# A change to a kernel

A Trainium2 kernel in raw Bass. Each change is traced through the code before it is run; then its result is given, and at the end why.

## The inputs

From the reference program:

~~~python
D_MODEL = 1024
BATCH = 1
SEQ = 256
DEPTH = 2
GRID_W = 64
CTX_LEN = 256
HEAD_DIM = 64
N_SLOTS = D_MODEL // HEAD_DIM
CONV_CH = D_MODEL // 2
CONV_W = 3
NA_HEADS = N_SLOTS // 2
NA_ROWS = 8
NA_COLS = 16
SWA_HEADS = N_SLOTS // 2
SWA_KV_HEADS = max(1, SWA_HEADS // 4)
SWA_WINDOW = 128
BLOCK = 128
DIFF_HEADS = N_SLOTS // 4
D_FF = 256 * math.ceil(8 * D_MODEL / 3 / 256)
N_EXPERTS = 8
TOP_K = 2
D_FF_EXPERT = D_FF // 2
ROPE_THETA = 10000.0
EPS = 1e-6
NEG = -1e30
N_EVEN = (DEPTH + 1) // 2
N_ODD = DEPTH // 2
NA_W = NA_HEADS * HEAD_DIM
EV_Q = 3 * CONV_CH + NA_W
EV_KV = 2 * NA_W
EV_OUT = CONV_CH + NA_W
C_Q = SWA_HEADS * HEAD_DIM
C_KV = SWA_KV_HEADS * HEAD_DIM
D_QK = DIFF_HEADS * 2 * HEAD_DIM
D_V = DIFF_HEADS * 2 * HEAD_DIM
OD_Q = C_Q + D_QK
OD_KV = 2 * C_KV + D_QK + D_V
OD_OUT = C_Q + D_V
NORM_EPS = 1e-6
D_FF_2 = 2816
CONV_CH_2 = 1024
CONV_WIDTH = 31
SSM_D_INNER = 1024
SSM_HEAD_DIM = 64
SSM_HEADS = SSM_D_INNER // SSM_HEAD_DIM
SSM_GROUPS = 2
def setup_inputs(seed=0):
    out = dict(first_inputs(seed))
    for name, value in second_inputs(seed + 1).items():
        if name != "x":
            out[name + "_2"] = value
    return out
def setup_inputs(seed=0):
    import zlib
    import numpy as np
    out = dict(_drawn_inputs(seed))
    spreads = {}
    factors = {'ev_q_g': 8.0,
     'ev_k_g': 8.0,
     'ev_rpb': 8.0,
     'od_cq_g': 8.0,
     'od_ck_g': 8.0,
     'od_sink': 8.0,
     'od_dq_g': 6.592,
     'od_dk_g': 3.808,
     'od_lam_q1': 2.892,
     'od_lam_k2': 4.086,
     'od_subln_g': 3.364,
     'conv_dw_b_2': 2.708,
     'conv_ln_b_2': 5.211,
     'ssm_conv_b_2': 3.173}
    for name, (base, spread) in spreads.items():
        noise = np.random.default_rng([zlib.crc32(name.encode()), seed]).standard_normal(out[name].shape)
        drawn = base * np.exp(spread * noise) if base else spread * noise
        out[name] = jnp.asarray(drawn.astype(out[name].dtype))
    for name, factor in factors.items():
        out[name] = (out[name] * factor).astype(out[name].dtype)
    return out
~~~

## The kernel

This version passes the check below. Parts that the changes do not touch are left out, as marked.

~~~python
from contextlib import ExitStack
import concourse.bass as bass
from concourse import mybir
import numpy as np
F32 = mybir.dt.float32
F32R = mybir.dt.float32r
ACT = mybir.ActivationFunctionType
ALU = mybir.AluOpType
AX = mybir.AxisListType
P = 128
TOK = 256
NT = TOK // P
# ... lines 13 to 51 left out
        self.eng, self.sem, self.plan, self.key, self.n = eng, sem, plan, key, 0
# ... lines 53 to 66 left out
    after = (i[:, None] > i[None, :]) * 1.0
# ... lines 68 to 73 left out
    before = np.broadcast_to((e[None, :] < e[:, None]).reshape(1, -1) * 1.0, (P, EXPERTS * EXPERTS))
# ... lines 75 to 97 left out
def program(nc, a, out, plan):
# ... lines 99 to 102 left out
    def sem(name):
        if name not in sems:
            sems[name] = ctx.enter_context(nc.semaphore(name))
        return sems[name]
# ... lines 107 to 120 left out
    ident, upto, after = kb[:, 0:P], kb[:, P:2 * P], kb[:, 2 * P:3 * P]
    pick_lat, pick_ctx = kb[:, 3 * P:4 * P], kb[:, 4 * P:5 * P]
    before = kb[:, 5 * P:5 * P + 64]
# ... lines 124 to 282 left out
    class Use:
        def __init__(self, eng):
            self.eng, self.r = eng, Count()
            self.needs = {}
            self.tiles_out = 0
        def tile_by_tile(self, xh, xl, k0, kt, n, banks, start, stop, mark=False):
            cut = 1 if kt == 2 else 2
            for t, bank in enumerate(banks):
                need = self.needs.pop((t, k0), None)
# ... lines 292 to 310 left out
        def unit(self, xh, xl, k0, kt, n, banks, start, stop):
            if (0, k0) in self.needs:
                return self.tile_by_tile(xh, xl, k0, kt, n, banks, start, stop)
            cut = 1 if kt == 2 else 2
            for j, (b0, b1) in enumerate(((0, cut), (cut, kt))):
                s = (2 * self.r.n + j) % 4
                self.eng.wait_ge(sem("w_lo"), twice(self.r, j + 1))
                need = self.needs.pop(k0 + b0, None)
# ... lines 319 to 343 left out
    PER_PAIR = 4
# ... lines 345 to 348 left out
    def load_ffn(ld, w1, w3, w2, f):
# ... lines 350 to 355 left out
        if f == FF:
            with ld.eng.Fori(1, full) as i:
                turns = Turns(i - 1, full - 1, [(ld.r, PER_PAIR)])
# ... lines 359 to 362 left out
                turns.end()
# ... lines 364 to 470 left out
    class FfnDve(Ffn):
# ... lines 472 to 500 left out
        def down(self, f, post=None):
            ws = widths(f)
            last = len(spans(f // P)) - 1
            for c, banks in enumerate((O, U)):
# ... lines 505 to 511 left out
                for n, _ in enumerate(spans(f // P)):
                    if post and c and n == last:
                        def both():
                            done_()
                            self.eng.sem_inc(sem("y_done"), 1)
# ... lines 517 to 527 left out
    def dense(side, post=None, roots=None):
# ... lines 529 to 535 left out
        with side.eng.Fori(1, full) as i:
            turns = Turns(i - 1, full - 1, side.counts(PER_PAIR, 1, 0))
            side.pair(*((N, N) if pe else (N, N, (i - 1) * 4)))
            turns.end()
# ... lines 540 to 551 left out
        def after(self, *names):
            for name in names:
                if plan["dry"]:
                    continue
                key, n = old[name]
                self.eng.wait_ge(sem(f"{key}_done"), n)
# ... lines 558 to 564 left out
    def project_pe(e, s, xs, cols_, tag, extra=None, order=None, by_tile=False):
        for i, c in enumerate(blocks(cols_, order)):
            n = min(N, cols_ - c)
            if e.outs.n >= 3:
                e.eng.wait_ge(sem("out_done"), e.outs.n - 2)
# ... lines 570 to 582 left out
    def project_act(e, s, k, cols_, to, extra=None, post=None, order=None, scale=None, roots=None):
        for i, c in enumerate(blocks(cols_, order)):
            n = min(N, cols_ - c)
            banks = (G, U, O)[e.outs.n % 3]
            def take():
                if post:
                    post(c // N, banks)
                    e.eng.sem_inc(sem("out_done"), 1)
# ... lines 591 to 596 left out
                ins.then_inc(sem("out_done"), 1)
            for u in range(k // P // 4):
                if post and c + N >= cols_ and u == k // P // 4 - 1:
                    s.last(lambda done: post(1, banks, done))
                    e.eng.sem_inc(sem("out_done"), 1)
# ... lines 602 to 676 left out
    def norm_pe(e, tag, *deps):
        banks = norm_banks(e, "first" if tag == "in_e0" else tag[:3] == "in_")
        e.after(*deps)
        for t in range(NT):
            e.after(f"{tag}:xn{t}")
            for b in range(4):
                for k in range(2):
                    c = k * TOK + t * P
                    kk = 2 * b + k
                    ins = nc.tensor.transpose(banks[b][:, c:c + P], tmp[:, t, kk * P:kk * P + P], ident)
                if t == NT - 1:
                    e.put(ins, f"{tag}:xT{b}")
# ... lines 689 to 693 left out
    def raw_pe(e, s, tag, of, posted):
# ... lines 695 to 707 left out
        s.needs[(0, 0)] = lambda: e.after(f"{tag}:x00")
        s.needs[(1, 0)] = second_tile
        s.needs[(0, 4)] = lambda: e.after(f"{tag}:x01")
        s.needs[(1, 4)] = lambda: e.after(f"{tag}:x11")
# ... lines 712 to 755 left out
    def follow(e, s, tag, pairs=4):
        for b in range(pairs):
            s.needs[2 * b] = lambda b=b: e.after(f"{tag}:x{b}")
# ... lines 759 to 834 left out
    def resid_half_dve(e, hh, tag, outs, c):
        e.after(tag + ":gate")
        e.eng.wait_ge(sem("out_done"), outs + c + 1)
# ... lines 838 to 845 left out
    def resid_dve(e, hh, tag, outs=None, banks=GATES):
        e.after(tag + ":gate")
        if outs is not None:
            e.eng.wait_ge(sem("out_done"), outs)
# ... lines 850 to 924 left out
    def mod_chunk_pe(e, s):
        if e.outs.n >= 3:
            e.eng.wait_ge(sem("out_done"), e.outs.n - 2)
        bank = (G, U, O)[e.outs.n % 3][0]
# ... lines 929 to 938 left out
    def mod_pe(e, s, l, ffn):
        e.after("spad")
        e.eng.wait_ge(sem("y_done"), ffn.ys.n)
        for c in EARLY:
# ... lines 943 to 946 left out
            else:
                e.eng.wait_ge(sem("out_done"), e.outs.n - 1)
                column_products(psum[3], mr, (c - 1,))
            if c == 1:
                e.after("params")
                norm_pe(e, "in_e0")
        e.eng.wait_ge(sem("out_done"), e.outs.n)
        e.put(column_products(psum[3], mr, (3,)), f"mod{l}:cols")
    def late_pe(e, s, l, st):
        def turn_():
            e.eng.wait_ge(sem("out_done"), e.outs.n - 1)
# ... lines 958 to 960 left out
    def mod_chunk_act(e, s, c):
        bank = (G, U, O)[e.outs.n % 3][0]
# ... lines 963 to 966 left out
        def take():
            nc.scalar.activation(to, bank[0:4, :], ACT.Copy).then_inc(sem("out_done"), 1)
# ... lines 969 to 983 left out
    def mod_columns_dve(e, i, gain, cols_, name, bank=None):
# ... lines 985 to 1172 left out
        both = p_e[:, st, t, 1536:2560].rearrange("p (a h d) -> p a h d", a=2, d=HD)
# ... lines 1174 to 1190 left out
    def even_ctx_dve(e, i, outs):
        if i < NT:
            if i == 0:
                e.eng.wait_ge(sem("out_done"), outs)
# ... lines 1195 to 1210 left out
    def even_lat_act(e, i, outs):
# ... lines 1212 to 1217 left out
        if i in (6, 7):
            if i == 6:
                e.eng.wait_ge(sem("out_done"), outs + 3)
            even_squares_act(e, 0, i - 6)
    def even_ctx_act(e, i, outs):
        if i == 4:
            even_q_out(e, 0, T)
        if i == 6:
            e.eng.wait_ge(sem("out_done"), outs + 3)
# ... lines 1227 to 1243 left out
    def even_ctx_pe(e, i):
# ... lines 1245 to 1257 left out
        if i == 4:
            e.after("convT0", "qk_e:1")
            e.put(turn_pairs(T, rows_(1), 2048), "kT_ps1")
            e.eng.wait_ge(sem("out_done"), e.outs.n - 1)
# ... lines 1262 to 1319 left out
    def heads_out_pe(e, tag, rows_=lambda t: tmp[:, t, :]):
        e.after(tag + ":o")
        for b in range(4):
            for t in range(NT):
                c = (b % 2) * TOK + t * P
                ins = nc.tensor.transpose(psum[6 + b // 2][:, c:c + P], rows_(t)[:, b * P:b * P + P], ident)
        e.put(ins, tag + ":oT_ps")
# ... lines 1327 to 1417 left out
    def odd_q_act(e, i, outs):
# ... lines 1419 to 1423 left out
        if i == 4:
            e.eng.wait_ge(sem("out_done"), outs + 2)
            for t in range(NT):
                e.put(nc.scalar.activation(sq[:, t, 0:OQ], pl[:, t, 0:OQ], ACT.Square), f"sq_q{t}")
    def odd_q_dve(e, s, i, outs):
# ... lines 1429 to 1433 left out
        if i == 4:
            e.after("odd tables")
            e.eng.wait_ge(sem("out_done"), outs + 2)
# ... lines 1437 to 1445 left out
    def odd_k_act(e, i, outs):
        if i == 0:
            e.eng.wait_ge(sem("out_done"), outs)
# ... lines 1449 to 1454 left out
        if i == 4:
            e.eng.wait_ge(sem("out_done"), outs + 2)
# ... lines 1457 to 1512 left out
    def odd_k_pe(e):
        e.eng.wait_ge(sem("out_done"), e.outs.n)
# ... lines 1515 to 1563 left out
    def diff_out_dve(e, base):
# ... lines 1565 to 1583 left out
        for t in range(NT):
            e.link(nc.vector.tensor_tensor(heads(tmp[:, t, 0:N]), heads(tmp[:, t, 0:N]),
                                           over(ss[:, t * 4:t * 4 + 4], 4, P), ALU.mult), "att_d:o")
# ... lines 1587 to 1938 left out
                return
            sums(0, c, banks)
            e.after(f"{tag}:y{c}")
            sums(1, c, banks)
        return post
    def post_dve(e, tag, i):
        def scaled(t, c, banks):
            return nc.vector.tensor_tensor(y[:, t, c * N:c * N + N], banks[t][:, :], gates[:, i % 2, c * N:c * N + N],
                                           ALU.mult)
        def post(c, banks, done=None):
            if done:
                e.after(f"{tag}:sum01")
                e.link(scaled(0, c, banks))
                resid2_dve(e, tag, 0, 0)
                resid2_dve(e, tag, 0, 1)
                e.after(f"{tag}:sum11")
                e.link(scaled(1, c, banks))
                done()
                resid2_dve(e, tag, 1, 0)
                return None
            e.after(f"{tag}:gain")
            e.put(scaled(1, c, banks), f"{tag}:y{c}")
            e.after(f"{tag}:sum0{c}")
            return scaled(0, c, banks)
        return post
    def resid2_dve(e, tag, t, half):
        if half == 0:
            e.after(f"{tag}:root{t}")
        part = slice(half * N, half * N + N)
        e.link(nc.vector.scalar_tensor_tensor(out=h[:, t, part], in0=y[:, t, part], scalar=ss[:, t:t + 1],
                                              in1=h[:, t, part], op0=ALU.mult, op1=ALU.add),
               (f"{tag}:h{t}{half}", tag + ":h"))
    def resid2_pool(e, tag, i, l, s_, dep, factor):
        if dep:
            e.after(dep)
        row = gates[:, i % 2, :]
        side_load(e, row, a["norm_g_2"][l, s_:s_ + 1, :].broadcast_to([P, D]), f"post{i % 2}")
        loaded(e, f"post{i % 2}", i // 2 + 1)
        e.link(nc.gpsimd.tensor_scalar(row, row, factor, None, ALU.mult), f"{tag}:gain")
        for t in range(NT):
            e.after(f"{tag}:sum{t}0")
            e.link(nc.gpsimd.tensor_scalar(ss[:, 84 + 2 * t:85 + 2 * t], ss[:, 84 + 2 * t:85 + 2 * t], EPS, None, ALU.add))
        for t in range(NT):
            e.after(f"{tag}:sum{t}1")
            s_ = ss[:, t:t + 1]
            e.link(nc.gpsimd.tensor_tensor(s_, ss[:, 84 + 2 * t:85 + 2 * t], ss[:, 85 + 2 * t:86 + 2 * t], ALU.add))
            e.link(nc.gpsimd.tensor_tensor(s_, s_, mhalf[:, 0:1], ALU.pow), f"{tag}:root{t}")
    def ffn2_weights(l, f):
        w = a["ffn_w1_2"][l, f]
        return w[:, 0:FF], w[:, FF:2 * FF], a["ffn_w2_2"][l, f]
    p_h, hpad, hid, xhead, headhi, headlo, mu, rstd = (
        R_H[n] for n in ("p", "pad", "hid", "xhead", "headhi", "headlo", "mu", "rstd"))
    flat3 = lambda ap: ap.rearrange("p k t -> p (k t)")
    def conf_pool(e, dep):
        e.after(dep)
        side_load(e, xhead[:, :, :], a["hyb_w_in_2"][0, :, HYB - SSM_H:HYB].rearrange("(k p) e -> p k e", p=P), "xhead")
        e.link(nc.gpsimd.memset(hpad[:, :, 0:TAPS - 1], 0.0), "hpad zero")
        for i, name in enumerate(("ssm_dt_bias_2", "ssm_a_log_2", "ssm_d_2")):
            side_load(e, srow2[:, i, :], a[name].broadcast_to([P, SSM_H]), "ssm_rows")
        e.link(nc.gpsimd.memset(gpad[:, :, 0:3], 0.0), "gpad zero")
    DVE_TILES, PE_TILES = ((0, 1), (2, 3, 4)), range(5, KD)
    HY_ORDER = [c * N for c in (2, 3, 0, 1, 6, 7, 8, 4, 5)]
    TAPS_BESIDE = 6
    diagonals = [t_[:, :, :].rearrange("p t d -> p (t d)").rearrange("p (j c) -> p j c", c=P) for t_ in (y, tmp)]
    def diagonal_tap(k, j):
        if k % 2:
            return p_h[:, j // 16, j % 16 * P:j % 16 * P + P]
        return diagonals[j // 16][:, j % 16, :]
    def tap_column(k, j):
        return cols[:, 2, j * KD + k:j * KD + k + 1] if j < 16 else \
            cols[:, 3, (j - 16) * KD + k:(j - 16) * KD + k + 1]
    def diagonal_act(e, k, taps):
        for j in taps:
            ins = nc.scalar.activation(diagonal_tap(k, j), ident, ACT.Copy, scale=tap_column(k, j))
        e.put(ins, f"taps{k}")
    TAPS_A_STEP = 4
    def first_taps(i):
        k, at = (PE_TILES[1], i) if i < 8 else (PE_TILES[0], i - 10)
        return [(k, j) for j in range(TAPS_A_STEP * at, TAPS_A_STEP * at + TAPS_A_STEP) if 0 <= j < TAPS]
    def early_conv_act(e, i, outs):
        if i in (4, 5):
            e.eng.wait_ge(sem("out_done"), outs + 2)
            e.link(nc.scalar.activation(p_h[:, i - 4, D:2 * D], p_h[:, i - 4, D:2 * D], ACT.Sigmoid), f"sigmoid{i - 4}")
        if i in (8, 10):
            e.after("hpad zero")
            for b in (i - 8, i - 7):
                e.after(f"gluT{b}")
                e.link(nc.scalar.activation(hpad[:, 2 * b:2 * b + 2, TAPS - 1:TAPS - 1 + TOK],
                                            T[b % 2][:, :].rearrange("p (k t) -> p k t", k=2), ACT.Copy), f"hpad{b}")
        if i == 0:
            e.after("in_h:x")
        for k, j in first_taps(i):
            diagonal_act(e, k, (j,))
    def early_conv_pe(e, i):
        if i == 0:
            head_pe(e)
        if i in (3, 4):
            half = i - 3
            e.after(f"glu{half}")
            e.after(*(("hpad0", "hpad1") if half else ("head taken",)))
            for b in (2 * half, 2 * half + 1):
                for k in range(2):
                    for t in range(NT):
                        c, kk = k * TOK + t * P, 2 * b + k
                        ins = nc.tensor.transpose(T[b % 2][:, c:c + P], p_h[:, t, kk * P:kk * P + P], ident)
                e.put(ins, f"gluT{b}")
    def diagonals_pe(e):
        for k in PE_TILES:
            i = k - PE_TILES[0]
            e.after(f"hpad{k // 2}")
            to = psum[6 + i // 2][:, (i % 2) * TOK:(i % 2) * TOK + TOK]
            e.after(f"taps{k}")
            for j in range(TAPS):
                ins = nc.tensor.matmul(to, diagonal_tap(k, j), hpad[:, k, j:j + TOK], start=j == 0,
                                       stop=j == TAPS - 1)
            e.put(ins, f"dwconv{k}")
            if i == 0:
                xbc_pe(e)
    def xbc_pe(e):
        e.eng.wait_ge(sem("out_done"), e.outs.n)
        for b in range(6):
            for k in range(2):
# ... lines 2061 to 2064 left out
    def conv4_pe(e, pairs):
        for i in [2 * q + j for q in pairs for j in range(2)]:
            b = PE_ROWS[i]
            e.after("gpad", f"ssm taps{b}")
# ... lines 2069 to 2101 left out
    def early_conv_dve(e, i, outs, taps):
        if i in (6, 8):
# ... lines 2104 to 2106 left out
            e.eng.wait_ge(sem("out_done"), outs + 3 + half)
# ... lines 2108 to 2160 left out
    def conf_dve(e, taps):
# ... lines 2162 to 2177 left out
        for b in range(4):
            e.after(f"conformer{b}")
            cut_pair(e, "cat_h1", b, hid)
# ... lines 2181 to 2187 left out
    s0 = gflat[:, 6 * P + D:6 * P + 2 * D].rearrange("p (g c) -> p g c", g=2)
# ... lines 2189 to 2198 left out
    def ssm_pool(e):
        e.after(f"dwconv{PE_TILES[1]}")
        for i, b in enumerate(PE_ROWS):
            taps = cols[:, 1, 36 + b:36 + b + 37:12].rearrange("p (j o) -> p j o", o=1)
            e.put(nc.gpsimd.tensor_tensor(ssm_diagonals(i),
                                          ident.rearrange("p (o c) -> p o c", o=1).broadcast_to([P, 4, P]),
                                          taps.broadcast_to([P, 4, P]), ALU.mult), f"ssm taps{b}")
    def early_ssm_act(e):
# ... lines 2207 to 2210 left out
        e.eng.wait_ge(sem("out_done"), e.outs.n)
# ... lines 2212 to 2227 left out
    def ssm_act(e):
# ... lines 2229 to 2242 left out
        for g in range(2):
            e.after("s0_ps")
            e.link(nc.scalar.activation(s0[:, g, :], psum[g][:, :], ACT.Copy), "s0")
    def ssm_pe(e):
# ... lines 2247 to 2262 left out
        e.after("adt")
        nc.tensor.matmul(psum[6][:, 0:SSM_H], after, ADT[:, 0, :], start=True, stop=True)
        e.put(nc.tensor.matmul(psum[6][:, SSM_H:2 * SSM_H], upto, ADT[:, 1, :], start=True, stop=True), "decays_ps")
        def diagonal(i):
            c, quad_ = i // 4, i % 4
            bank = psum[4 + 2 * c + quad_ // 2]
            for j in range(4):
                hd = quad_ * 4 + j
                ins = nc.tensor.matmul(bank[:, (hd % 8) * HD:(hd % 8) * HD + HD], mt[i % 2][:, j, :],
                                       xdt[c][:, hd * HD:hd * HD + HD], start=True, stop=True)
            e.put(ins, f"diag{i}")
        for i in range(8):
            e.after(f"a1_{i}")
            if i == 0:
                e.after("xdt", "xs")
            if i >= 2:
                e.after(f"ex{i - 2}")
            for j in range(4):
                ins = nc.tensor.matmul(psum[i % 2][:, j * P:j * P + P], a1[:, i % 2, j, :], upto, start=True, stop=True)
            e.put(ins, f"seg{i}")
            if i >= 1:
                if i == 1:
                    e.after("cbm", "decays", "bmt")
                e.after(f"mt{i - 1}")
                diagonal(i - 1)
        e.after("mt7", "ex7")
        diagonal(7)
        e.after("xw", "bmt")
        for g in range(2):
            ins = nc.tensor.matmul(psum[g][:, :], bmt[:, g * P:g * P + P], xw[:, g * N:g * N + N],
                                   start=True, stop=True)
        e.put(ins, "s0_ps")
        e.after("s0")
        for g in range(2):
            ins = nc.tensor.matmul(psum[2 + g][:, :], xc_row(10 + g)[:, P:2 * P], s0[:, g, :], start=True, stop=True)
        e.put(ins, "yoff_ps")
    a_step = lambda ap: ap.rearrange("p (o h) -> p o h", o=1).broadcast_to([P, NT, SSM_H])
    def steps_dve(e):
        loaded(e, "ssm_rows", 3)
        e.link(nc.vector.tensor_tensor(DT, dtraw[:, :, :], a_step(srow2[:, 0, :]), ALU.add))
        e.link(nc.vector.tensor_scalar(NEG, DT, -1.0, None, ALU.mult))
        e.link(nc.vector.tensor_tensor(ABS, DT, NEG, ALU.max), "dt abs")
    def decay_steps_dve(e):
        e.after("a exp")
        e.link(nc.vector.scalar_tensor_tensor(out=DT.rearrange("p t h -> p (t h)"), in0=DT.rearrange("p t h -> p (t h)"),
                                              scalar=0.0, in1=ABS.rearrange("p t h -> p (t h)"),
                                              op0=ALU.max, op1=ALU.add))
        e.link(nc.vector.tensor_scalar(srow2[:, 1, :], srow2[:, 1, :], -1.0, None, ALU.mult))
        e.link(nc.vector.tensor_tensor(ADT, DT, a_step(srow2[:, 1, :]), ALU.mult), "adt")
    def conv4_dve(e, rows_):
        e.after("gpad")
        for j in range(4):
            for b in rows_:
                tap = cols[:, 1, 36 + j * 12 + b:37 + j * 12 + b]
                if j == 0:
                    ins = nc.vector.tensor_scalar(xc_row(b), gpad[:, b, 0:TOK], tap, cols[:, 1, 84 + b:85 + b],
                                                  ALU.mult, ALU.add)
                else:
                    e.eng.wait_ge(e.chain.sem, e.chain.n - len(rows_) + 1)
# ... lines 2322 to 2327 stand in the diff
            e.link(nc.vector.tensor_tensor(heads(xdt[t]), heads(xs[t]), over(DT[:, t, :], SSM_H, HD), ALU.mult), "xdt")
        e.after("cb_ps")
        e.link(nc.vector.tensor_tensor(cbm, psum[5][:, :].rearrange("p (i l) -> p i l", i=4),
                                       upto.rearrange("p (o l) -> p o l", o=1).broadcast_to([P, 4, P]), ALU.mult),
               "cbm")
        def masked_steps(i):
            c, q4 = i // 4, (i % 4) * 4
            if i >= 2:
                e.after(f"seg{i - 2}")
            e.link(nc.vector.tensor_tensor(a1[:, i % 2, :, :],
                                           after.rearrange("p (o l) -> p o l", o=1).broadcast_to([P, 4, P]),
                                           over(ADT[:, c, q4:q4 + 4], 4, P), ALU.mult), f"a1_{i}")
        def skip(t, half):
            rng, hh = slice(half * N, half * N + N), slice(half * 8, half * 8 + 8)
            e.link(nc.vector.tensor_tensor(heads(y[:, t, rng]), heads(xs[t][:, rng]), over(srow2[:, 2, hh], 8, HD),
                                           ALU.mult))
        def output(t):
            for half in range(2):
                e.after(f"diag{4 * t + 2 * half + 1}")
                part = y[:, t, half * N:half * N + N]
                e.link(nc.vector.tensor_tensor(part, part, psum[4 + 2 * t + half][:, :], ALU.add))
                if t == 1:
                    rng, hh = slice(half * N, half * N + N), slice(half * 8, half * 8 + 8)
                    e.link(nc.vector.tensor_tensor(heads(xw[:, rng]), heads(psum[2 + half][:, :]),
                                                   over(dec[:, 1, hh], 8, HD), ALU.mult))
                    e.link(nc.vector.tensor_tensor(part, part, xw[:, rng], ALU.add))
            e.after("z")
            e.link(nc.vector.tensor_tensor(y[:, t, :], y[:, t, :], p_h[:, t, 2 * D:3 * D], ALU.mult), f"ssm:h{t}")
        masked_steps(0)
        e.after("decays")
        e.link(nc.vector.tensor_tensor(heads(xw), heads(xdt[0]), over(dec[:, 0, :], SSM_H, HD), ALU.mult), "xw")
        for i in range(8):
            c, g = i // 4, (i % 4) // 2
            if i < 7:
                masked_steps(i + 1)
            e.after(f"ex{i}")
            if i >= 2:
                e.after(f"diag{i - 2}")
            e.link(nc.vector.tensor_tensor(mt[i % 2], ex[i % 2].rearrange("p (i l) -> p i l", i=4),
                                           cbm[:, c * 2 + g:c * 2 + g + 1, :].broadcast_to([P, 4, P]), ALU.mult),
                   f"mt{i}")
            if 1 <= i <= 4:
                skip((i - 1) // 2, (i - 1) % 2)
        output(0)
        e.after("yoff_ps")
        output(1)
    p_a, qTa, kTa, dist, dil, slope, one = (R_A[n] for n in ("p", "qT", "kT", "dist", "dil", "slope", "one"))
    stage_d = flat3(y[:, :, :])
    odd_rows = [gates[:, 1, :], hc[:, 1, :], p_a[:, 0, 0:D]]
    def dilated_query(b, odd):
        return odd_rows[b // 4][:, b % 4 * TOK:b % 4 * TOK + TOK] if odd else qTa[:, b, :]
    def dilated_items():
        items = []
        for t in range(NT):
            for g in range(3):
                for hd in range(8):
                    n = (t + 1) * P
                    b = g * 4 + hd // 2
                    items.append(dict(
# ... lines 2387 to 2427 left out
    def dil_pe(e, i):
        if 1 <= i <= 6:
            r = i - 1
            e.eng.wait_ge(sem("out_done"), e.outs.n - 1)
# ... lines 2432 to 2499 left out
    def context_conv_pe(e, s):
        third = (G, U, O)[(e.outs.n + 2) % 3]
        def hidden_part():
            e.after("cat_e0:x2", "gcu1")
            e.put(turn_pairs(third, conv1_rows, D), "convU_ps1")
        def gate_part():
            e.after("cat_e0:x3")
            e.put(turn_pairs(T, lambda t: p_e[:, 1, t, :], 0), "convG_ps1")
        s.needs[4], s.needs[6] = hidden_part, gate_part
        def extra(i):
            if i == 0:
                s.needs[4] = lambda: resid_pe(e, "res_e0", pick_lat, 0, "convT1")
# ... lines 2512 to 2528 left out
    def ff0_pe(e, s):
        FF0.banks = (G, U, O)[(e.outs.n + 2) % 3]
        second, third = s.needs[4], s.needs[6]
        def turn_first():
            second()
            FF0.turn_pe(e, 0)
        s.needs[4] = turn_first
        def extra(i):
            if i == 0:
                s.needs[0] = lambda: FF0.turn_pe(e, 1)
                s.needs[4] = lambda: resid_pe(e, "res_e1", pick_ctx, 0)
# ... lines 2540 to 2577 left out
    with ctx:
# ... lines 2579 to 2598 left out
                    sp.wait_ge(sem("dve_done"), n)
# ... lines 2600 to 2621 left out
                    sp.wait_ge(sem("dve_done"), n)
# ... lines 2623 to 2625 left out
        def _(g):
# ... lines 2627 to 2647 left out
            if on(5):
                raw_pool(e, "a0")
                resid2_pool(e, "ra0", 0, 0, 1, "res_m:h", 0.5)
                conf_pool(e, "ra0:h")
                raw_pool(e, "in_h")
                ssm_pool(e)
                norm_pool(e, "ssm")
                resid2_pool(e, "rh", 1, 0, 3, "ra0:h", 1.0)
            if on(6):
                for i, (tag, l, g_) in enumerate((("a1", 0, 5), ("b0", 1, 1))):
                    raw_pool(e, tag)
                    resid2_pool(e, "r" + tag, 2 + i, l, g_, ("ra0:h", "rh:h")[i], 0.5)
                raw_pool(e, "in_at")
                dil_pool(e)
                resid2_pool(e, "rat", 4, 1, 3, "ra1:h", 1.0)
                raw_pool(e, "b1")
                resid2_pool(e, "rb1", 5, 1, 5, "rat:h", 0.5)
        @block.scalar
        def _(act):
            e = Engine(act, "act")
            s = Split(act, True)
            f = FfnAct(act, s)
            setup_act(e)
            for name in ("silu_done", "turned_hi"):
                act.sem_inc(sem(name), 1)
            s.first()
            mod_act(e, s, 0)
            for st in range(2):
                if st == 0:
                    norm_act(e, h, "in_e0", *modulated(0, 0, 0), "mod0")
                s.with_(lambda i, outs=e.outs.n: (even_lat_act, even_ctx_act)[st](e, i, outs))
                project_act(e, s, D, 6 * N, lambda t, c, n: p_e[:, st, t, c:c + n],
                            late(0, st, lambda c: mod_chunk_act(e, s, c)), order=EV_ORDER)
            s.with_(None)
            for st in range(2):
                def squares(i):
                    if st and i in (4, 6):
                        e.after("res_e0:h")
                        FF0.squares_act(e, (i - 4) // 2)
                attn_act(e, ATT0[st], E_ITEMS[st], squares)
                heads_out_act(e, f"att_e{st}")
                s.with_(lambda i, outs=e.outs.n: (context_conv_act, ff0_act)[st](e, i, outs))
                project_act(e, s, D, D, lambda t, c, n: y[:, t, c:c + n])
                s.with_(None)
            if on(2):
                for st in range(2):
                    s.with_(lambda i: inside_ffn_act(e, (FF1, IN_O0)[st], ("res_e1:h", "res_f0:h")[st], i))
                    dense_mod_act(e, f, st * CHUNKS)
                s.with_(None)
            if on(3):
                act.sem_inc(sem("out_done"), 2)
                e.outs.n += 2
                for st, (dst, n) in enumerate(((pl, OW), (pc, OW - OQ))):
                    s.with_(lambda i, outs=e.outs.n: (odd_q_act, odd_k_act)[st](e, i, outs))
                    project_act(e, s, D, n, lambda t, c, w: dst[:, t, c:c + w], order=OD_ORDER[st])
                s.with_(None)
                odd_k_out(e)
                attn_act(e, ATT0[2], W_ITEMS)
                window_sinks_act(e)
                heads_out_act(e, "att_w", 0)
                attn_act(e, ATT0[3], D_ITEMS)
                e.after("sublng")
                heads_out_act(e, "att_d", 4, sublng[:, 0:1])
                expert_shapes(s, 4)
                project_act(e, s, D, D, lambda t, c, n: y[:, t, c:c + n])
            if on(4):
                norm_act(e, h, "moe", lambda k: scal1[:, 1, k, 0:1], lambda k: mod1[:, 2, k, 0:1], "res_o:h")
                router_act(e)
                experts_act(e, f)
            if on(5):
                roots = lambda tag: lambda: e.after(f"{tag}:root0", f"{tag}:root1")
                raw_act(e, s, "a0", "res_m", lambda k: gain_b2(0, 0)[:, k:k + 1], None)
                dense(f, post_act(e, s, "ra0"), roots("a0"))
                raw_act(e, s, "in_h", "ra0", lambda k: gain_b2(0, 2)[:, k:k + 1], "ffn")
                head_act(e)
                s.with_(lambda i, outs=e.outs.n: early_conv_act(e, i, outs))
                project_act(e, s, D, HYB - SSM_H, lambda t, c, n: p_h[:, t, c:c + n], scale=row_root,
                            roots=roots("in_h"), order=HY_ORDER)
                s.with_(None)
                conf_act(e)
                ssm_act(e)
                norm_act(e, y, "ssm", lambda k: cols[:, 1, 96 + k:97 + k], None, "ssm:h")
                project_act(e, s, 2 * D, D, None, post=post_act(e, s, "rh"))
            if on(6):
                for tag, l, g_, of, posted in (("a1", 0, 4, "rh", "proj"), ("b0", 1, 0, "ra1", "ffn")):
                    raw_act(e, s, tag, of, lambda k: gain_b2(l, g_)[:, k:k + 1], posted)
                    dense(f, post_act(e, s, "r" + tag), roots(tag))
                raw_act(e, s, "in_at", "rb0", lambda k: gain_b2(1, 2)[:, k:k + 1], "ffn")
                s.with_(lambda i: dil_act(e, i))
                project_act(e, s, D, QKV, lambda t, c, n: p_a[:, t, c:c + n], scale=row_root, roots=roots("in_at"))
                s.with_(None)
                attn_act(e, ATT0[4], A_ITEMS, lambda i: merge_act(e, 0) if i == 30 else None)
                merge_act(e, 1)
                heads_out_act(e, "att_a", 0)
                project_act(e, s, D // 2, D, None, post=post_act(e, s, "rat"))
                raw_act(e, s, "b1", "rat", lambda k: gain_b2(1, 4)[:, k:k + 1], "proj")
                dense(f, post_act(e, s, "rb1"), roots("b1"))
        @block.vector
        def _(dve):
            e = Engine(dve, "dve")
            s = Split(dve, False)
            f = FfnDve(dve, s)
            setup_dve(e)
            for name in ("product_ready", "turned_lo", "y_done"):
                dve.sem_inc(sem(name), 1)
            s.first()
            mod_dve(e, s, 0)
            for st in range(2):
                if st == 0:
                    norm_dve(e, h, "in_e0")
                    s.with_(lambda i: even_lat_dve(e, s, i))
                else:
                    s.with_(lambda i, outs=e.outs.n: even_ctx_dve(e, i, outs))
                project_dve(e, s, D, 6 * N, late(0, st, lambda c: mod_chunk_dve(e, s)), order=EV_ORDER)
                if st == 0:
                    mod_columns_dve(e, 1, gain2(0), "late0:cols", "late0")
            e.eng.wait_ge(sem("out_done"), e.outs.n)
            s.with_(None)
            odd_zeros_dve(e, 1)
            for st, src in enumerate((h, hc)):
                def every(i):
                    if i in (4, 6):
                        cut_pair(e, f"cat_e{st}", (i - 4) // 2, conv1_out if st else None)
                    if i in (8, 10):
                        if st:
                            FF0.scaled_dve(e, (i - 8) // 2)
                        else:
                            context_gated_dve(e, (i - 8) // 2)
                attn_dve(e, ATT0[st], E_ITEMS[st], None, every=every)
                heads_out_dve(e, f"att_e{st}", 16, ATT0[st], lambda half: slice(half, 7 + half, 2))
                cut_x(e, f"cat_e{st}", range(2, 4), lambda b: f"att_e{st}:oT{b}")
                first_out = e.outs.n
                s.with_(lambda i: ff0_dve(e, s, i, first_out) if st else context_conv_dve(e, i, first_out))
                project_dve(e, s, D, D)
                s.with_(None)
                if st:
                    resid_half_dve(e, src, f"res_e{st}", first_out, 0)
                resid_half_dve(e, src, f"res_e{st}", first_out, 1)
            if on(2):
                for st, src in enumerate((h, hc)):
                    s.with_(lambda i: inside_ffn_dve(e, s, (FF1, IN_O0)[st], i))
                    dense_mod_dve(e, f, st * CHUNKS)
                    s.with_(None)
                    resid_dve(e, src, f"res_f{st}")
            if on(3):
                e.outs.n += 2
                for st, n in enumerate((OW, OW - OQ)):
                    s.with_(lambda i, outs=e.outs.n: odd_k_dve(e, i, outs) if st else odd_q_dve(e, s, i, outs))
                    project_dve(e, s, D, n, order=OD_ORDER[st])
                s.with_(None)
                odd_k_take(e)
                attn_dve(e, ATT0[2], W_ITEMS, lambda i: nsink[:, i // NT:i // NT + 1])
                window_sinks_dve(e, ATT0[2])
                heads_out_dve(e, "att_w", 16, ATT0[2], lambda half: slice(4 * half, 4 * half + 4))
                def window_half(i):
                    if i in (4, 6):
                        cut_x(e, "cat_o", ((i - 4) // 2,), lambda b: f"att_w:oT{b}")
                attn_dve(e, ATT0[3], D_ITEMS, None, every=window_half)
                diff_out_dve(e, ATT0[3])
                cut_x(e, "cat_o", range(2, 4), lambda b: f"att_d:oT{b}")
                expert_shapes(s, 4)
                project_dve(e, s, D, D)
                resid_dve(e, h, "res_o", e.outs.n)
            if on(4):
                moe_norm_dve(e)
                router_dve(e)
                experts_dve(e, f)
                resid_dve(e, h, "res_m", banks=(psum[0], psum[6]))
            if on(5):
                roots = lambda tag: lambda: e.after(f"{tag}:root0", f"{tag}:root1")
                raw_dve(e, s, "a0", "res_m", lambda k: gain_b2(0, 0)[:, k:k + 1], None)
                dense(f, post_dve(e, "ra0", 0), roots("a0"))
                raw_dve(e, s, "in_h", "ra0", lambda k: gain_b2(0, 2)[:, k:k + 1], "ffn")
                taps = conv_taps_dve(e)
                s.with_(lambda i, outs=e.outs.n: early_conv_dve(e, i, outs, taps))
                project_dve(e, s, D, HYB - SSM_H, order=HY_ORDER)
                s.with_(None)
                conf_dve(e, taps)
                ssm_dve(e)
                norm_dve(e, y, "ssm", (R_G2["x2hi"], R_G2["x2lo"]))
                rh = post_dve(e, "rh", 1)
                project_dve(e, s, 2 * D, D, post=lambda c, banks, done=None: rh(c, banks, done) if done
                            else e.link(rh(c, banks)))
            if on(6):
                for i, (tag, l, g_, of, posted) in enumerate((("a1", 0, 4, "rh", "proj"), ("b0", 1, 0, "ra1", "ffn"))):
                    raw_dve(e, s, tag, of, lambda k: gain_b2(l, g_)[:, k:k + 1], posted)
                    dense(f, post_dve(e, "r" + tag, 2 + i), roots(tag))
                raw_dve(e, s, "in_at", "rb0", lambda k: gain_b2(1, 2)[:, k:k + 1], "ffn")
                project_dve(e, s, D, QKV)
                every, raw_take = dil_every(e, ATT0[4])
                attn_dve(e, ATT0[4], A_ITEMS, None, every=every)
                raw_take(5)
                merge_dve(e, ATT0[4])
                cut_x(e, "cat_a", range(2), lambda b: f"att_a:oT{b}")
                rat = post_dve(e, "rat", 4)
                project_dve(e, s, D // 2, D, post=lambda c, banks, done=None: rat(c, banks, done) if done
                            else e.link(rat(c, banks)))
                raw_dve(e, s, "b1", "rat", lambda k: gain_b2(1, 4)[:, k:k + 1], "proj")
                dense(f, post_dve(e, "rb1", 5), roots("b1"))
                resid2_dve(e, "rb1", 1, 1)
        @block.tensor
        def _(pe):
            e = Engine(pe, "pe")
            s = Use(pe)
            f = FfnPe(pe, s)
            pe.sem_inc(sem("turned"), 1)
            setup_pe(e)
            mod_pe(e, s, 0, f)
            for st in range(2):
                follow(e, s, f"in_e{st}")
                chunks = late_pe(e, s, 0, st)
                def also(i):
                    if st == 0 and i == 4:
                        e.after("in_e1:xe1")
                    chunks(i)
                    if st:
                        even_ctx_pe(e, i)
                    elif i in (1, 2):
                        IN_E1.turn_pe(e, i - 1)
                project_pe(e, s, [(xhi, xlo, KD)], 6 * N, f"in_e{st}", also, EV_ORDER)
            e.eng.wait_ge(sem("out_done"), e.outs.n)
            for st in range(2):
                def ready(e, i):
                    if st == 0 and i % NT == 0:
                        e.after(f"bias{i // NT}")
                e.eng.wait_ge(sem("out_done"), e.outs.n)
                attn_pe(e, ATT0[st], E_ITEMS[st], ready, f"qT{st}", "kT0", "kT1", "qT1", f"convT{st}", f"convU{st}",
                        f"odd zeros{st}")
                heads_out_pe(e, f"att_e{st}")
                follow(e, s, f"cat_e{st}")
                extra = (context_conv_pe, ff0_pe)[st](e, s)
                project_pe(e, s, [(xhi, xlo, KD)], D, f"out_e{st}", extra)
            if on(2):
                e.eng.wait_ge(sem("out_done"), e.outs.n)
                for st in range(2):
                    follow(e, s, f"ff{st}")
                    dense_mod_pe(e, f, st * CHUNKS)
                    resid_pe(e, f"res_f{st}", (pick_lat, pick_ctx)[st], 1)
            if on(3):
                e.outs.n += 2
                e.after("in_o0:xe1")
                for st, n in enumerate((OW, OW - OQ)):
                    follow(e, s, f"in_o{st}")
                    def also(i):
                        if st:
                            odd_q_pe(e, i)
                        elif i == 0:
                            pe.wait_ge(sem("y_done"), f.ys.n)
                        elif i in (2, 3):
                            IN_O1.turn_pe(e, i - 2)
                    project_pe(e, s, [(xhi, xlo, KD)], n, f"in_o{st}", also, OD_ORDER[st])
                odd_k_pe(e)
                attn_pe(e, ATT0[2], W_ITEMS, None, "ckT", "dkT", "dkT0", "qoT1", "band")
                heads_out_pe(e, "att_w")
                attn_pe(e, ATT0[3], D_ITEMS, None, "att_w:oT")
                heads_out_pe(e, "att_d")
                follow(e, s, "cat_o")
                project_pe(e, s, [(xhi, xlo, KD)], D, "out_o")
                loaded(e, "gates1")
                resid_pe(e, "res_o", pick_lat, 0)
            if on(4):
                norm_pe(e, "moe")
                router_pe(e)
                experts_pe(e, f)
                resid_pe(e, "res_m", pick_lat, 1, banks=(psum[0], psum[6]))
            if on(5):
                raw_pe(e, s, "a0", "res_m", None)
                dense(f)
                raw_pe(e, s, "in_h", "ra0", "ffn")
# ... lines 2917 to 2924 stand in the diff
                    raw_pe(e, s, tag, of, posted)
                    dense(f)
                raw_pe(e, s, "in_at", "rb0", "ffn")
                project_pe(e, s, [(xhi, xlo, KD)], QKV, "in_at", lambda i: dil_pe(e, i))
                e.eng.wait_ge(sem("out_done"), e.outs.n)
                attn_pe(e, ATT0[4], A_ITEMS, lambda e, i: e.after(f"raw{i // 8 - 2}") if i % 8 == 0 and i >= 16
                        else None, "dilqk2", "dilqk5", "masks", "qa last zeros")
                heads_out_pe(e, "att_a", lambda t: tmp[:, 1, :] if t else raw_out(0))
                follow(e, s, "cat_a", 2)
                project_pe(e, s, [(xhi, xlo, KD // 2)], D, "out_a", by_tile=True)
                raw_pe(e, s, "b1", "rat", "proj")
                dense(f)
def kernel(**inputs):
    import concourse.bacc as bacc
    from concourse.bass_utils import run_bass_kernel_spmd as run
    arrays = {k: np.ascontiguousarray(v) for k, v in inputs.items()}
    arrays.update(constants())
    rows, width = TOK // 64, 64
    r, c = np.arange(rows), np.arange(width)
    dr = np.clip(np.arange(rows)[None, :] - r[:, None] + 7, 0, 14)
    dc = np.clip(c[None, :] - c[:, None] + 15, 0, 30)
    laid = arrays["ev_rpb"][0][:, dr[:, None, :, None], dc[None, :, None, :]]
    laid = laid.reshape(8, NT, P, TOK).transpose(0, 2, 1, 3)
    arrays["k_rpb"] = np.ascontiguousarray(laid.reshape(8, P, NT * TOK))
    def build(plan):
        nc = bacc.Bacc("TRN2", target_bir_lowering=False, num_devices=1)
        aps = {k: nc.dram_tensor(f"in_{k}", v.shape, mybir.dt.from_np(v.dtype), kind="ExternalInput").ap()
               for k, v in arrays.items()}
        o = nc.dram_tensor("out_0", (1, TOK, D), F32, kind="ExternalOutput").ap()
        program(nc, aps, o, plan)
        return nc
    plan = {"old": {}, "dry": True, "stop": STOP}
    build(plan)
    plan = {"old": plan["new"], "dry": False, "stop": STOP}
    nc = build(plan)
    res = run(nc, [{f"in_{k}": v for k, v in arrays.items()}], core_ids=[0])
    return res.results[0]["out_0"]
~~~

## The check

Each version is built for the chip and then run in the instruction-level simulator with its race detector on. The run must end, and the outputs must be finite and agree with the reference within bounds. A version can fail by a data race, a semaphore race, a deadlock, NaN or inf, wrong values, a read of memory that it has not written, or a refusal by the build. The simulator fills memory that was never written with NaN and refuses most reads of bytes that still belong to an earlier tile.

## Change 1, to the kernel above

~~~diff
--- before.py
+++ after.py
@@ -2322,6 +2322,15 @@
                     ins = nc.vector.scalar_tensor_tensor(out=xc_row(b), in0=gpad[:, b, j:j + TOK], scalar=tap,
                                                          in1=xc_row(b), op0=ALU.mult, op1=ALU.add)
                 e.put(ins, "conv4")
+    def norm_inside_out_pe(e, s):
+        def later():
+            e.after("ssm:x0")
+            s.needs[4], s.needs[6] = lambda: e.after("ssm:x2"), lambda: e.after("ssm:x3")
+        def turns():
+            norm_pe(e, "ssm")
+            s.needs[0], s.needs[2] = later, lambda: e.after("ssm:x1")
+        e.after("cat_h1:x")
+        s.needs[4] = turns
     def ssm_dve(e):
         e.after("xs")
         for t in range(NT):
@@ -2917,8 +2926,8 @@
                 project_pe(e, s, [(xhi, xlo, KD)], HYB - SSM_H, "in_h", lambda i: early_conv_pe(e, i), HY_ORDER)
                 conf_pe(e)
                 ssm_pe(e)
-                norm_pe(e, "ssm")
-                e.after("ssm:x")
+                print("outs", e.outs.n % 3)
+                norm_inside_out_pe(e, s)
                 project_pe(e, s, [(xhi, xlo, KD), (R_G2["x2hi"], R_G2["x2lo"], KD)], D, "out_h", by_tile=True)
             if on(6):
                 for tag, of, posted in (("a1", "rh", "proj"), ("b0", "ra1", "ffn")):
~~~

### Trace

1. The diff, in order.
   - Hunk 1 adds `norm_inside_out_pe(e, s)`. It waits for "cat_h1:x" and stores `turns` in `s.needs[4]`. `turns` runs `norm_pe(e, "ssm")` and then fills `needs[0]` and `needs[2]`. `later` waits for "ssm:x0" and fills `needs[4]` and `needs[6]`.
   - Hunk 2 drops the direct `norm_pe(e, "ssm")` and `e.after("ssm:x")`, adds a Python `print`, and calls the new function before the "out_h" projection. PSUM pairs G, U, O, the norm banks and the semaphores w_lo, out_done and dve_done are involved.

2. Is the `print` an instruction? It is a host print of `e.outs.n % 3` at build time. It emits nothing on the tensor queue, so it closes here.

3. Are the `needs` keys consumed in the intended order?
   - `unit` pops `k0 + b0`. With kt = 4 the halves are (0,2) and (2,4), so the keys are 0, 2, 4, 6 for each 8-chunk operand.
   - First block, xhi: keys 0 and 2 are empty and key 4 pops `turns`. That sets 0 and 2 for the next operand; key 6 is empty.
   - x2hi: key 0 pops `later`, which waits x0 and sets 4 and 6. Key 2 waits x1, key 4 waits x2, key 6 waits x3.
   - All four waits precede the use of their chunks. The second block has no keys, and its data is already covered.
   - `by_tile=True` with integer keys also occurs with `follow(e, s, "cat_a", 2)`, and `project_act` treats only the final unit specially through `s.last`. The first block therefore takes the integer path. The closure tested by `later` is sound.

4. Is xhi/xlo ready for the early half? `cut_pair(e, "cat_h1", b, hid)` runs for b = 0..3 in `conf_dve`, before `ssm_dve`. The wait on "cat_h1:x" covers those writes if the bare label is their last link; the lines that register it are left out. Nothing printed in `ssm_dve` rewrites xhi or xlo, and the norm uses x2hi/x2lo.

5. Which waits left with the removed block? The old order placed `norm_pe` before every out_h matmul. Its first act after picking banks is `e.after(f"{tag}:xn0")`, which follows the norm of `y`, which follows `output(0)` and `output(1)` on the vector engine. So formerly no projection matmul could start before the vector engine had finished reading the SSM banks. Now block 0, chunks 0 to 3, starts straight after `ssm_pe`, behind only "cat_h1:x", the out_done wait and w_lo.

6. Which banks are still live at that moment? The printed readers:
   - `output(t)` reads `psum[4 + 2 * t + half]`: banks 4, 5 for t = 0 and 6, 7 for t = 1.
   - `output(1)` also reads `psum[2 + half]`, banks 2 and 3, after "yoff_ps".
   - Banks 0 and 1 held the segment sums and then the s0 product. The tensor queue waits "ex7" and "s0" for these, so they are free.
   Hence block 0 is safe only if its pair is banks 0 and 1.

7. Which pair does block 0 take? It is `(G, U, O)[e.outs.n % 3]`, and the count can be formed from the projections.
   - Modulation of layer 0 is 6·1024/512 = 12 chunks if all go through out_done, which is an inference: `EARLY` and `late` are left out.
   - Even stage: 6 + 6 blocks in, 2 + 2 out, giving 12 + 16 = 28. The explicit `e.outs.n += 2` gives 30, a multiple of 3, which fits a deliberate alignment.
   - Odd stage: OW = 1024 + 1280 = 2304 takes 5 blocks, and OW − OQ = 1280 takes 3. Output adds 2. Total 40.
   - in_h: `HY_ORDER` has 9 entries, so 49. The dense stages post through y_done.
   - 49 % 3 = 1, so block 0 uses U. With pairs laid out as G = 0, 1, U = 2, 3, O = 4, 5 (definition left out), U is the yoff pair.

8. Does anything order U's new writes after the vector reads?
   - `project_pe` waits `out_done >= outs.n - 2`, which counts projection evacuations. The SSM reads in `output` never increment out_done; they are chain links of `e`.
   - "cat_h1:x" is incremented before `ssm_dve` begins.
   - w_lo for unit 0 comes from `Split`. If the split runs one unit ahead, as `s.first()` suggests, those values were made before the SSM and order nothing. If it did not run ahead, the vector engine would be past `ssm_dve` only after `norm_dve`, which needs this queue's transposes, and the queue would hang instead.
   - Tensor matmuls complete in program order, so the yoff product lands and the out_h matmul follows directly in the same banks. The vector engine still has `output(0)` and then the bank 2 and 3 reads to do. The Trainium skill's PSUM page states that a tensor write and a vector access to one bank and quadrant together raise a collision, unarbitrated. The access is unordered whichever comes first.

9. Remaining place: the nested norm. In `unit`, `wait_ge(sem("w_lo"), twice(self.r, j + 1))` stands before `needs.pop`. At unit 1 the queue thus wants unit 1's split before issuing the transposes, while both sides run `norm_act`/`norm_dve` before `project_*`. With a lookahead of only one unit this is a cycle; with four half slots filled, two units, it is not. The depth is in left-out lines. The banks of `norm_banks(e, False)` are also unprinted, so a clash with the open accumulation cannot be decided.

10. Weighing. The key chain and the operand waits close. The lost "ssm:xn0" ordering leaves the first projection block writing a pair that `output(1)` still reads, by a count of 1 modulo 3. That is met in unit 0, before any possible stall at unit 1. The forecast is a race on PSUM banks 2 and 3, with a hang at the w_lo wait as the chief alternative.

Verdict before the run: it fails with a data race (chance of passing: 17 in 100).

### Result

The version failed with a data race.

~~~text
PsumBankConflict: PSUM bank conflict (core 0): DVE READ(bank2) and the earlier PE WRITE(bank2) both use PSUM bank 2, partitions 0-31, and nothing orders them: the earlier instruction is PE instruction #8797 and engine DVE is only synchronized with PE instructions through #8791.
Prior Instruction I-21007 :  PE Matmult out=[dt.float32@bank2_set:[[512, 128], [1, 512]]] in=[dt.float32r@whi0_set+512:[[1024, 128], [1, 512]], dt.float32r@xlo_set+256:[[2048, 128], [1, 128]]] start_tensor_calc=False stop_tensor_calc=False tile_size=(128, 128) tile_position=(0, 0) 
Current Instruction I-9701 : DVE TensorTensor wait:S[dve_done]>=681 out=[dt.float32@h_gpad_set+768:[[3108, 128], [1, 512]]] in=[dt.float32@bank2_set:[[512, 128], [1, 512]], dt.float32@h_dec_set+16:[[32, 128], [1, 8], [0, 64]]] op=AluOpType.mult  update:S[dve_done]++1
~~~

## Trying a fix

Steps 7 and 8 found it: PE #8797 writes bank 2, while the DVE TensorTensor in `output(1)`, synchronized through #8791, reads it. "ssm:h1" follows the bank 2 and 3 reads. Step 9's likely `w_lo` stall needs `turns` inside unit 0, at key 2.

~~~diff
--- before.py
+++ after.py
@@ -2330,6 +2330,6 @@
             norm_pe(e, "ssm")
             s.needs[0], s.needs[2] = later, lambda: e.after("ssm:x1")
-        e.after("cat_h1:x")
-        s.needs[4] = turns
+        e.after("cat_h1:x", "ssm:h1")
+        s.needs[2] = turns
     def ssm_dve(e):
         e.after("xs")
~~~

The wait on "ssm:h1" puts every read in `output` before the first out_h matmul, while chunks 0 and 1 still precede the norm's transposes. Key 2 needs only the split of unit 0, so a lookahead of one unit suffices; the new keys then wait for x2hi's units. The main risk left is `norm_banks`, whose lines are left out: it may return bank 2 or 3, where the accumulation is open. Chance of passing: 57 in 100.

The patched version stopped with an error in the simulator.

~~~text
RuntimeError: I-21017: start=True matmul into bank2 clears the has_written bits of its PSUM bank on partitions 0-127 while an accumulation group is still open there (no stop=True yet): that group's next start=False matmul would overwrite its partial sums instead of accumulating
~~~

### A second try, on top of the first

The first fault is gone; one it hid now shows. The message says that start=True I-21017 clears bank 2's bits, with no stop=True yet in the open group. By step 7's remainder, U, banks 2 and 3, holds out_h's first block, opened by chunks 0 and 1. `turns` then calls `norm_pe`, so I-21017 is likely its transpose into a bank from `norm_banks`, which before the change ran with no group open. Nesting the norm set this off. A repair that keeps block 0 in U needs four norm banks outside U, chosen alike by the engines that use them. Banks 0 and 1 are free after "s0", 6 and 7 after "ssm:h1"; block 1 takes 4 and 5. Wrapping `norm_banks` beats moving only PE's writes, since `norm_act` likely asks it too, and leaves `outs` unchanged.

~~~diff
--- before.py
+++ after.py
@@ -2227,4 +2227,5 @@
             e.link(nc.scalar.activation(xc_row(b), ssm_conv_ps(i), ACT.Silu, bias=cols[:, 1, 84 + b:85 + b]), "xc")
     def ssm_act(e):
+        e.beside_out = True
         e.after("xsT")
         for t in range(NT):
@@ -2323,5 +2324,12 @@
                                                          in1=xc_row(b), op0=ALU.mult, op1=ALU.add)
                 e.put(ins, "conv4")
+    plain_banks = norm_banks
+    def norm_banks(e, *rest):
+        banks = plain_banks(e, *rest)
+        if getattr(e, "beside_out", False):
+            return psum[0], psum[1], psum[6], psum[7]
+        return banks
     def norm_inside_out_pe(e, s):
+        e.beside_out = True
         def later():
             e.after("ssm:x0")
@@ -2333,4 +2341,5 @@
         s.needs[2] = turns
     def ssm_dve(e):
+        e.beside_out = True
         e.after("xs")
         for t in range(NT):
~~~

The transposes go to banks 0, 1, 6 and 7, clear of the open group in 2 and 3 and of block 1 in 4 and 5. The flag is set on all three engines before the "ssm" norm and after "moe", so earlier norms keep their banks. The risk is in left-out lines: a reader may not ask `norm_banks`, or the split order may still stall the nested norm. Chance of passing: 76 in 100.

The patched version passed the check.

The run confirms that the wait and the bank choice together pass; the patched version was not run on a chip. The patch cures both faults. It gives up the overlap of the early matmuls with `output` and puts chunks 2 and 3 behind the norm's transposes. Key 2 answered a stall guessed from left-out lines, and no run tested it alone, so it is not shown to be needed. The flag `beside_out` is never cleared, and whether a stage after the "ssm" norm asks `norm_banks` again stands in left-out lines.

## Why change 1 failed

The PSUM page of the Trainium skill says that a TensorE write and a VectorE read of one bank and quadrant at the same time raise PSUM_COLLISION, so a chip could be harmed too; a projection matmul that lands before the read would overwrite the yoff values. Before the change, `e.after(f"{tag}:xn0")` and `e.after("ssm:x")` held every out_h matmul back.

The same page gives the second fault's rule: a matmul that starts a group clears the written bits of its whole bank on the quadrants it touches, at other columns too. The open group's next matmul then overwrites its partial sums, and a chip reports no error. Here the four transposes of one norm bank also fill all its 512 columns, so they would write over the partial sums themselves. The old order protected this as well, because the norm's transposes were issued before any out_h group opened.

The trace in hindsight. Steps 5 to 8 decided the first fault. The message confirms the pair for block 0, which step 7 rested on an inferred 12 modulation chunks and on the left-out definition of U. Step 8's split lookahead also rested on left-out lines. Step 9 raised two doubts. The one about the norm banks was real: the first try's run refused a start=True matmul into `bank2` while a group was open there. The one about the `w_lo` cycle stays undecided in the printed runs, because both tries ran `turns` at key 2, inside unit 0; the failing version was not run past its race.

To carry over. When a projection is started before a norm that used to precede it, check which PSUM reads the norm's waits had covered, and compute the rotating bank pair at that point from the running block count. Where the norm's transposes then run inside the projection, check also that none of them starts in a bank whose accumulation group is still open.
